# A change to a kernel

A Trainium2 kernel in raw Bass. Each change is traced through the code before it is run; then its result is given, and at the end why.

## The inputs

From the reference program:

~~~python
D_MODEL = 1024
BATCH = 1
SEQ = 256
DEPTH = 2
N_MIXERS = 2
N_CONV_LAYERS = (DEPTH + 1) // 2
N_ATTN_LAYERS = DEPTH // 2
N_HEADS = 16
HEAD_DIM = D_MODEL // N_HEADS
MOBA_BLOCK = 256
MOBA_TOP_K = 3
Q_CHUNK = 64
CONV_WIDTH = 31
D_FF = 4 * D_MODEL
N_MOD = 6
EPS = 1e-6
GRID_W = 64
CTX_LEN = 256
CHUNK = 128
A_WIDTH = 2 * D_MODEL
A_GROUPS = 8
A_GW = A_WIDTH // A_GROUPS
HEAD_DIM_2 = 64
N_HEADS_2 = D_MODEL // HEAD_DIM_2
N_KV_HEADS = N_HEADS_2 // 4
GQA_GROUP = N_HEADS_2 // N_KV_HEADS
B_WIDTH = N_HEADS_2 * HEAD_DIM_2
KV_WIDTH = N_KV_HEADS * HEAD_DIM_2
WINDOW = 128
ATT_BLOCK = 128
BAND = ATT_BLOCK + 2 * WINDOW
ROPE_AXIS_DIM = HEAD_DIM_2 // 2
ROPE_BASE = 10000.0
LN_EPS = 1e-5
NEG_INF = -1e30
_drawn_inputs = setup_inputs
def setup_inputs(seed=0):
    out = dict(first_inputs(seed))
    for name, value in second_inputs(seed + 1).items():
        if name != "x":
            out[name + "_2"] = value
    return out
def setup_inputs(seed=0):
    import zlib
    import numpy as np
    out = dict(_drawn_inputs(seed))
    spreads = {}
    factors = {'conv_b_in': 8.0,
     'conv_dw_b': 7.645,
     'conv_ln_b': 8.0,
     'conv_b_out': 8.0,
     'attn_q_norm_g': 8.0,
     'attn_k_norm_g': 6.382,
     'ctx_2': 8.0,
     'c_ctx_2': 4.108,
     'ada_b_2': 8.0,
     'ln_b_2': 4.027,
     'a_ln_g_2': 8.0,
     'a_ln_b_2': 8.0,
     'a_b_s_2': 8.0,
     'b_w_in_2': 2.703,
     'b_sink_2': 64.0,
     'b_w_out_2': 2.768}
    for name, (base, spread) in spreads.items():
        noise = np.random.default_rng([zlib.crc32(name.encode()), seed]).standard_normal(out[name].shape)
        drawn = base * np.exp(spread * noise) if base else spread * noise
        out[name] = __import__('jax').numpy.asarray(drawn.astype(out[name].dtype))
    for name, factor in factors.items():
        out[name] = (out[name] * factor).astype(out[name].dtype)
    return out
~~~

## The kernel

This version passes the check below. Parts that the changes do not touch are left out, as marked.

~~~python
import math
from contextlib import ExitStack
import numpy as np
import concourse.bass as bass
from concourse import mybir
P = 128
D = 1024
KT = D // P
T = 256
UC = 256
UNIT = KT * UC
RING = 4
SPLITS = 2
PAIRS = 3
HEADS = 16
# ... lines 16 to 18 left out
SHIFTS = 4
STEPS = 8
CHANS = P // SHIFTS
REACH = T + SHIFTS * (STEPS - 1)
DIAGS = 2 * STEPS * SHIFTS
# ... lines 24 to 36 left out
UNITS = []
for j in range(4):
    UNITS += [("conv_a", j), ("conv_g", j)]
CONV_OUT = len(UNITS)
# ... lines 41 to 43 left out
QKV = len(UNITS)
UNITS += [("q", j) for j in range(4)] + [("k", j) for j in range(4)] + [("v", j) for j in range(4)]
WO = len(UNITS)
# ... lines 47 to 57 left out
MIX_B = len(UNITS)
UNITS += [("b_q", j) for j in range(4)] + [("b_z", 0), ("b_z", 1), ("b_k", 0)]
UNITS += [("b_z", 2), ("b_z", 3), ("b_v", 0)]
B_OUT = len(UNITS)
UNITS += [("b_out", j) for j in range(4)]
NW = len(UNITS)
VECTORS = [(block, layer, part) for block, parts in ((1, 6), (2, 3)) for layer in range(2)
           for part in range(parts)]
VEC = {v: i for i, v in enumerate(VECTORS)}
MOD_BEFORE = [0] * NW
# ... lines 68 to 74 stand in the diff
    46, 47, 48, 49, 50, 51, 52, 53,
    55, 56, 62, 64,
# ... lines 77 to 85 left out
WHERE = []
BESIDE = {}
_done = len(FIRST_CHUNKS)
for s in range(NW):
# ... lines 90 to 95 left out
    WHERE.append(len(STREAM))
    STREAM.append(("w", s))
    if two_rows:
        assert len(two_rows) == 1
        BESIDE[s] = len(STREAM)
        STREAM += two_rows
NS = len(STREAM)
EARLY = FIRST_UNITS + 1
PLACES = RING + 2
def place(n):
    return n if n < EARLY else n - EARLY + RING if n < EARLY + 2 else (n - 2) % RING
# ... lines 107 to 114 stand in the diff
def mod_ops(vi):
    block, layer, part = VECTORS[vi]
# ... lines 117 to 121 left out
def consumed(n):
    return n + 1 - FIRST_UNITS
# ... lines 124 to 130 left out
JOINED += [B_OUT, B_OUT + 1, B_OUT + 2]
ON_X = ("w2", "wo", "b_out")
DRAINED = []
ACT_DONE = {}
X_DONE = {}
_n = {"act": 0, "dve": 0, "x": 0, "value": 0, "sum": 0}
for w, u in enumerate(UNITS):
# ... lines 138 to 140 left out
    else:
        _n[who] += 4 * (u[1] % 2) if u[0] == "a_v" else UPDATES.get(u[0], 1)
        ACT_DONE[w], X_DONE[w] = _n["act"], _n["x"]
# ... lines 144 to 155 left out
AHEAD = {MLP0 + 1: 1, QKV + 1: 0, MLP1 + 1: 1, MIX_B + 1: 2}
BEHIND = (WO + 1, B_OUT + 1)
# ... lines 158 to 200 left out
def build(nc, stream, first_in, cols_in, cond_in, const_in, x_in, ctx_in, ws_in, bs_in, out):
    with ExitStack() as ctx:
        def sb(name, shape, dt=F32):
            return ctx.enter_context(nc.sbuf_tensor(name, shape, dt))
        def sem(name):
            return ctx.enter_context(nc.semaphore(name))
# ... lines 207 to 213 left out
        V = sb("V", [P, 8192])
        HT = sb("HT", [P, KT * T])
        cond = sb("cond", [P, 2, D])
# ... lines 217 to 225 left out
        GX = sb("GX", [P, 1024])
# ... lines 227 to 239 left out
        sm = sb("sm", [P, 3, 12])
        prod = ctx.enter_context(nc.psum_tensor("prod", [P, PAIRS, 1024], F32))
# ... lines 242 to 258 left out
        by_head = SM[:, 0, 0:KT * HEADS]
        spread = GX[0:HEADS, :]
        rk = SM[0:HEADS, 0, T:2 * T]
        rq = rows[0:HEADS, 0, :]
# ... lines 263 to 267 left out
        U = V[:, 0:KT * (T + PAD)].rearrange("p (k t) -> p k t", k=KT)
        CV = V[:, 2304:2304 + 2048].rearrange("p (k t) -> p k t", k=KT)
        TS = V[:, 4352:4352 + 2048].rearrange("p (k t) -> p k t", k=KT)
        Q = V[:, 0:2048].rearrange("p (k t) -> p k t", k=KT)
        K1 = V[:, 2048:4096].rearrange("p (k t) -> p k t", k=KT)
        V1 = V[:, 4096:6144].rearrange("p (t c) -> p t c", t=2)
        VA = V[:, :].rearrange("p (t c) -> p t c", t=4)
        K2 = V[:, 2048:3072].rearrange("p (k t) -> p k t", k=2)
        V2 = V[:, 3072:4096].rearrange("p (t c) -> p t c", t=4)
# ... lines 277 to 283 left out
        SZ = V[:, 4096:6144].rearrange("p (k t) -> p k t", k=KT)
        H2 = V[:, 6144:8192].rearrange("p (k t) -> p k t", k=KT)
        H = HT[:, :].rearrange("p (k t) -> p k t", k=KT)
        GU = [HT[:, 0:1024], GX[:, :]]
        TZ = HT[:, 1024:2048]
# ... lines 289 to 293 left out
        cond_2 = V[:, 6144:6144 + 2 * D].rearrange("p (i d) -> p i d", i=2)
        cond_t = V[:, 2304:2304 + 2 * D].rearrange("p (i d) -> p i d", i=2)
# ... lines 296 to 302 stand in the diff
        first_at += [flat[:, D * i:D * (i + 1)] for i in range(2)]
        first_at += [m[:, :, :].rearrange("p a b -> p (a b)") for m in (WS, BS, SM)] + [GX[:, :]]
        cond_row = cond[0:1, 1, :]
# ... lines 306 to 312 stand in the diff
              cond[:, :, :].rearrange("p b n -> p (b n)")[:, 0:3 * 513].rearrange("p (b n) -> p b n", b=3)]
        PT2 = V[:, 6144:8192].rearrange("p (o b n) -> p o b n", o=2, b=2)
# ... lines 315 to 359 left out
        drained = {"act": sem("drained_act"), "dve": sem("drained_dve"), "x": x_updated,
                   "value": sem("drained_values"),
                   "sum": sem("blocks_summed")}
        block_copied = sem("block_copied")
        x_scaled = sem("x_scaled")
# ... lines 365 to 371 stand in the diff
        gate_sigmoid = sem("gate_sigmoid")
        silu_done = sem("silu_done")
# ... lines 374 to 415 left out
        pair_exp = sem("pair_exp")
        pair_inverse = sem("pair_inverse")
        scaled_dve = sem("scaled_dve")
        scaled_pool = sem("scaled_pool")
        pair_turned = sem("pair_turned")
        pair_copied = sem("pair_copied")
# ... lines 422 to 427 left out
        def pair(w):
            return prod[:, w % PAIRS, :]
        def conv_bank(j):
            if j == 3:
                return tiles(CONV_OUT - 1, T)
            bank = prod[:, 2, 0:2 * T] if j == 2 else misc[:, j, :]
            return bank.rearrange("p (i t) -> p i t", i=2)
        def halves(w):
            if w in AHEAD:
                if AHEAD[w] == 2:
                    return XH[:, :, T:2 * T], XL[:, :, T:2 * T]
                c = UNIT * AHEAD[w]
# ... lines 440 to 443 left out
        def value_bank(c, t):
            if c % 2:
# ... lines 446 to 452 stand in the diff
        def tiles(w, n):
            return pair(w).rearrange("p (i t) -> p i t", i=2)[:, :, 0:n]
        A_OUT_2 = UNITS.index(("a_out", 1, 0))
        @block.sync
        def _(sp):
# ... lines 458 to 471 left out
            for n in range(FIRST_UNITS, NS):
                if EARLY <= n < EARLY + 2:
                    sp.wait_ge(first_dotted, n)
                elif EARLY + 2 <= n < EARLY + 2 + FIRST_UNITS:
                    sp.wait_ge(unit_done, n - EARLY - 1)
                elif n == EARLY + 2 + FIRST_UNITS:
                    sp.wait_ge(unit_consumed, consumed(FIRST_UNITS))
                elif n > EARLY + 2 + FIRST_UNITS:
                    sp.wait_ge(unit_consumed, consumed(n - RING))
                sp.dma_start(places[PLACE[n]], stream[n]).then_inc(slot_loaded[PLACE[n]], 16)
                if n == WHERE[MLP0 + 20]:
                    sp.wait_ge(acts_lo, SET[2])
                    sp.dma_start(cond_2, cond_in[:, 1:3, :]).then_inc(cond_loaded, 16)
                if n == WHERE[MLP1 + RING]:
                    sp.wait_ge(acts_lo, SET[5])
                    sp.dma_start(C[:, :, :], ctx_in).then_inc(ctx_loaded, 16)
                if n == WHERE[MLP0 + 4]:
                    sp.wait_ge(conv_summed, 4)
# ... lines 490 to 508 left out
        def _(act):
            A = nc.scalar.activation
            def split_hi(w):
                n = WHERE[w]
                act.wait_ge(slot_loaded[PLACE[n]], 16 * LOADS[n])
                if w >= FIRST_UNITS + SPLITS:
                    act.wait_ge(unit_done, w - 4 if w in AHEAD else w - SPLITS + 1)
                A(halves(w)[0], places[PLACE[n]].rearrange("p (k c) -> p k c", k=KT),
                  ACT.Copy).then_inc(weight_hi, 1)
# ... lines 518 to 538 left out
                        .then_inc(acts_hi, 1)
            def modulated_hi(m, src, c, which):
# ... lines 541 to 554 stand in the diff
                    A(CV[:, 2 * j + i, :], conv_bank(j)[:, i, :], ACT.Identity,
                      bias=cl("conv_dw_b", 2 * j + i)).then_inc(conv_copied, 1)
            def copy_block(w):
# ... lines 558 to 567 left out
                A(dst, tiles(w, 2 * T)[:, :, T:2 * T], ACT.Copy).then_inc(block_copied, 1)
            def gelu_values(w, places):
                c = UNITS[w][1] // 2
                for n in places:
# ... lines 572 to 576 left out
                    A(VA[:, t, 512 * c:512 * (c + 1)], value_bank(c, t), ACT.Gelu_apprx_tanh)\
                        .then_inc(drained["value"], 1)
            def drain(w):
# ... lines 580 to 585 left out
                elif w in JOINED:
                    act.wait_ge(drained["sum"], DRAINED[w][1])
# ... lines 588 to 592 left out
                if kind == "conv_g":
                    j = u[1]
                    for i in range(2):
                        if j >= 1:
                            act.wait_ge(drained["dve"], DRAINED[w - 2][1])
                        A(EV[:, j % 2, i * T:(i + 1) * T], tiles(w, T)[:, i, :], ACT.Sigmoid,
                          bias=cl("conv_b_in", 8 + 2 * j + i)).then_inc(gate_sigmoid, 1)
                elif kind == "conv_out":
                    j = u[1]
                    act.wait_ge(mod_step, MOD_DONE[2])
                    if j < 2:
                        act.wait_ge(drained["dve"], DRAINED[CONV_OUT - 1][1])
# ... lines 605 to 613 left out
                elif kind == "w1":
# ... lines 615 to 620 left out
                    A(ei, ei if w in JOINED else tiles(w, T), ACT.Relu).then_inc(drained["act"], 1)
                    act.wait_ge(drained["act"], ACT_DONE[w])
                    A(ei, ei, ACT.Square).then_inc(f_sq, 1)
                    act.wait_ge(f_sq, f + 1)
                    A(F_hi[:, u[2] % 2, 2 * u[3]:2 * u[3] + 2, :], ei, ACT.Copy).then_inc(f_hi, 1)
                elif kind in ("q", "k"):
# ... lines 627 to 630 left out
                    A(sq[:, 2 * j:2 * j + 2, :], dst[:, 2 * j:2 * j + 2, :] if w in JOINED else tiles(w, T),
                      ACT.Square).then_inc(drained["act"], 1)
                elif kind == "v":
                    j = u[1]
                    A(V1[:, :, UC * j:UC * (j + 1)],
                      pair(w)[:, 0:2 * UC].rearrange("p (t c) -> p t c", t=2), ACT.Copy)\
                        .then_inc(drained["act"], 1)
# ... lines 638 to 643 left out
                elif kind == "a_u":
# ... lines 645 to 647 left out
                    A(GU[j % 2], pair(w), ACT.Gelu_apprx_tanh).then_inc(drained["act"], 1)
                elif kind == "a_z":
# ... lines 650 to 656 left out
                    A(G_hi[:, 2 * (j % 4):2 * (j % 4) + 2, :], GU[j % 2].rearrange("p (i t) -> p i t", i=2),
                      ACT.Copy).then_inc(g_hi, 1)
                elif kind == "b_k":
                    A(K2[:, :, :], tiles(w, 2 * T), ACT.Copy).then_inc(drained["act"], 1)
                elif kind == "b_v":
                    A(V2[:, :, :], pair(w).rearrange("p (t c) -> p t c", t=4), ACT.Copy)\
                        .then_inc(drained["act"], 1)
                elif kind == "b_q":
                    j = u[1]
                    A(Q[:, 2 * j:2 * j + 2, :], tiles(w, T), ACT.Copy).then_inc(drained["act"], 1)
                elif kind == "b_z":
                    j = u[1]
                    if j >= 2:
                        act.wait_ge(drained["dve"], DRAINED[UNITS.index(("b_z", j - 2))][1])
# ... lines 671 to 687 left out
            def attention_1(a, b):
                for p in range(a, b):
                    if 5 <= p < KT + 5:
                        k = p - 5
                        act.wait_ge(alibi_out, k + 1)
                        A(XH[:, k, 0:T], misc[:, k % 2, 0:T], ACT.Copy).then_inc(acts_hi, 1)
                    def exponents(off):
                        b = p % 3
                        for t, (a, c) in enumerate(((0, P), (P, 3 * P))):
                            i = 2 * off + t
                            act.wait_ge(alibi_max, 4 * p + i + 1)
                            A(S1[off][:, b, a:c], S1[off][:, b, a:c], ACT.Exp,
                              bias=sm[:, b, i:i + 1], scale=-1.0,
                              accum_out=sm[:, b, 4 + i:5 + i]).then_inc(alibi_exp, 1)
                    if p < KT:
                        exponents(0)
                    if 2 <= p < KT + 2:
                        h = p - 2
                        act.wait_ge(alibi_turned, 2 * h + 1)
                        A(PT1[0][:, h % 2, :], prod[:, 1, 0:3 * P], ACT.Copy).then_inc(alibi_copied_act, 1)
                    if p < KT:
                        exponents(1)
                    if p == KT + 2:
                        split_hi(WO + 1)
            def roped_tiles_hi(a, b):
                for n in range(a, b):
# ... lines 714 to 719 stand in the diff
                        roped_tiles_hi(4, 5)
                    if p >= 6 and p % 2 == 0:
# ... lines 722 to 727 stand in the diff
                            act.wait_ge(pair_max, 2 * p + off + 1)
# ... lines 729 to 740 stand in the diff
                if n in (MLP0, QKV, MLP1):
                    i, s, shift = {MLP0: (2, 2, 3), QKV: (3, 3, 6), MLP1: (4, 5, 9)}[n]
# ... lines 743 to 745 left out
                elif n == CONV_OUT:
# ... lines 747 to 750 left out
                    for k in range(KT + 1):
# ... lines 752 to 755 left out
                        if k >= 1:
                            act.wait_ge(silu_done, k)
                            A(XH[:, k - 1, 0:T], TS[:, k - 1, :], ACT.Copy).then_inc(acts_hi, 1)
                elif n == WO:
                    attention_1(2, KT + 5)
                elif n == MIX_A:
                    act.wait_ge(row_sums, 1)
                    act.wait_ge(f_lo, 32)
                    A(RSB, misc[:, :, :].rearrange("p a (b c) -> p (a b) c", c=P), ACT.Copy)\
                        .then_inc(row_copied, 1)
                    act.wait_ge(acts_lo, SET[8])
                    A(X[:, :, :], X[:, :, :], ACT.Copy, scale=ALPHA).then_inc(x_scaled, 1)
                elif n == MIX_B:
# ... lines 769 to 771 left out
                    A(rows[:, 2, :], rs_row(5), ACT.Copy).then_inc(rs_copied, 1)
                elif n == B_OUT:
                    attention_2(2, HEADS + 5)
# ... lines 775 to 777 left out
            A(cond[:, 0, :], pair(2), ACT.Copy).then_inc(cond_ready, 1)
            act.wait_ge(params_loaded, 32)
            A(beta_x[:, :], cl("ln_b_2", 0, 8), ACT.Copy, scale=ALPHA).then_inc(beta_ready, 1)
# ... lines 781 to 785 left out
            for q in range(4):
# ... lines 787 to 792 left out
                A(XH[:, 2 * q:2 * q + 2, 0:T], H[:, 2 * q:2 * q + 2, :], ACT.Copy).then_inc(acts_hi, 2)
            split_hi(FIRST_UNITS)
            for s in range(FIRST_UNITS, NW + 2):
# ... lines 796 to 799 left out
                if s == WO + 1:
                    attention_1(0, 2)
# ... lines 802 to 814 stand in the diff
                if s + 1 in AHEAD:
# ... lines 816 to 820 left out
                if s >= 2 and s - 2 not in JOINED and s - 1 != A_OUT_2 and UNITS[s - 2][0] != "conv_g":
                    drain(s - 2)
# ... lines 823 to 828 stand in the diff
                    act.wait_ge(cond_loaded, 32)
                    A(cond_t, cond_2, ACT.Sigmoid).then_inc(cond_sigmoid, 1)
# ... lines 831 to 846 left out
                if s == CTX_AT + 4:
                    act.wait_ge(acts_lo, SET[7])
                    A(C[:, :, :], C[:, :, :], ACT.Copy, scale=ALPHA).then_inc(x_scaled, 1)
# ... lines 850 to 856 left out
                if s == NW:
# ... lines 858 to 867 left out
        def _(pool):
            scale = nc.gpsimd.tensor_scalar
            def set_sink(p):
                for off in range(2):
                    h = head_of(p // 2, off)
                    scale(S2[off][:, p % 3, 512:513], cl("sink", h), -1.0, None, ALU.mult)\
                        .then_inc(sink_set, 1)
            pool.wait_ge(params_loaded, 32)
            scale(neg_sink[:, :], cl("sink", 0, HEADS), -1.0, None, ALU.mult).then_inc(sink_negated, 1)
# ... lines 877 to 886 stand in the diff
                    m = S1[1][:, p % 3, a:c]
                    scale(m, m, sm[:, p % 3, 10 + t:11 + t], None, ALU.mult).then_inc(alibi_scaled_pool, 1)
# ... lines 889 to 892 left out
            for p in range(HEADS):
                pool.wait_ge(pair_inverse, p + 1)
                m = S2[1][:, p % 3, 0:512]
                scale(m, m, sm[:, p % 3, 5:6], None, ALU.mult).then_inc(scaled_pool, 1)
                if p + 3 < HEADS:
                    set_sink(p + 3)
        @block.vector
        def _(dve):
            vec = nc.vector
            stt, ts, tt = vec.scalar_tensor_tensor, vec.tensor_scalar, vec.tensor_tensor
            count = {"x": 0, "mod": 0, "dots": 0}
            def split_lo(w):
                n = WHERE[w]
                hi, lo = halves(w)
                split = w if w in AHEAD else w + 2 if w + 1 in AHEAD else w + 1
                dve.wait_ge(weight_hi, split - FIRST_UNITS)
                ins = tt(lo, places[PLACE[n]].rearrange("p (k c) -> p k c", k=KT),
                         hi.bitcast(F32), ALU.subtract)
                if w in AHEAD:
                    assert WHERE[w] == WHERE[w - 1] + 1
                    ins.then_inc(ahead_split, 1)
                    dve.wait_ge(ahead_split, sorted(AHEAD).index(w) + 1)
                else:
                    ins.then_inc(unit_consumed, 2 if w + 1 in AHEAD else 1)
# ... lines 917 to 920 left out
            def dots(n, pieces=(0, 1)):
                _, vi, quarter = STREAM[n]
                block_no = VECTORS[vi][0]
                dve.wait_ge(slot_loaded[PLACE[n]], 16 * LOADS[n])
                got = dot[:, vi % 2]
                if quarter == 0 and vi >= 2 and 0 in pieces:
                    dve.wait_ge(mod_step, MOD_DONE[vi - 2])
                for i in pieces:
                    k = 2 * quarter + i
                    w = places[PLACE[n]][:, i * D:(i + 1) * D]
                    if block_no == 2:
                        vec.tensor_tensor_reduce(scrap, w, cond[:, 0, :], 1.0, 0.0, ALU.mult, ALU.add,
                                                 got[:, 0, k:k + 1]).then_inc(dot_done, 1)
                        dve.wait_ge(dot_done, count_dots())
                        ins = vec.tensor_tensor_reduce(w, w, cond[:, 1, :], 1.0, 0.0, ALU.mult, ALU.add,
                                                       got[:, 1, k:k + 1])
                    else:
                        ins = vec.tensor_tensor_reduce(w, w, cond[:, 0, :], 1.0, 0.0, ALU.mult, ALU.add,
                                                       got[:, 0, k:k + 1])
                    if i == 1:
                        ins.then_inc(unit_consumed, 1)
                if n == LAST_CHUNK[vi] and 1 in pieces:
                    finish_vector(vi)
# ... lines 944 to 1018 left out
            def centre(n, src):
# ... lines 1020 to 1022 left out
                ts(mu, bank[:, T:2 * T], 1.0 / D, None, ALU.mult).then_inc(mean_ready, 1)
# ... lines 1024 to 1026 left out
            def take_first_mean(n, src, count):
                dve.wait_ge(first_summed, FIRST_INDEX[n] + 1)
                ts(first_mu, misc[:, 0, T:2 * T], 1.0 / (P * FIRST_MEAN[n]), None, ALU.mult).then_inc(mean_ready, 1)
# ... lines 1030 to 1042 left out
            def take_rest_mean(n, src, eps):
# ... lines 1044 to 1051 left out
                ts(token_rs[:, :], misc[:, 0, 0:2], 1.0 / D, eps, ALU.mult, ALU.add).then_inc(var_prep, 1)
                dve.wait_ge(rest_turned, m + 1)
                ts(mean, prod[:, RS_PAIR[n], 0:2], 1.0 / D, None, ALU.mult).then_inc(var_prep, 1)
# ... lines 1055 to 1060 left out
                stt(out=token_rs[:, :], in0=prod[:, RS_PAIR[n], 512:514], scalar=1.0 / D, in1=less,
                    op0=ALU.mult, op1=ALU.add).then_inc(var_prep, 1)
                dve.wait_ge(var_prep, done + 5)
                vec.reciprocal(token_rs[:, :], token_rs[:, :]).then_inc(var_prep, 1)
# ... lines 1065 to 1071 left out
            def variance(n, eps):
# ... lines 1073 to 1078 left out
                ts(var, bank, 1.0 / D, eps, ALU.mult, ALU.add).then_inc(var_prep, 1)
                dve.wait_ge(var_prep, VAR_DONE[n] - 1)
                vec.reciprocal(var, var).then_inc(var_prep, 1)
            def build_blocks(j):
                if j == 0:
                    dve.wait_ge(late_loaded, 32)
# ... lines 1085 to 1091 stand in the diff
            def scale_tile(n, k, src, dst, gain):
                if n in FIRST_MEAN:
# ... lines 1094 to 1110 left out
            def modulate_and_split(s, m, src, c, first, a):
                for k in range(a, a + 3):
                    if k < a + 2:
                        ts(H[:, k, :], src[:, k, :], mod2[:, 1, m, k:k + 1],
# ... lines 1115 to 1120 left out
            def join(w):
# ... lines 1122 to 1127 left out
                tt(dst, tiles(w, T), dst, ALU.add).then_inc(drained["sum"], 1)
            def drain(w, parts=(0, 1)):
# ... lines 1130 to 1135 left out
                if kind == "conv_g":
# ... lines 1137 to 1144 left out
                    ins.then_inc(drained["dve"], 1)
# ... lines 1146 to 1158 left out
                elif kind in ("w2", "wo", "b_out"):
# ... lines 1160 to 1162 left out
                    for i in range(2):
# ... lines 1164 to 1168 left out
                        if w in JOINED:
                            dve.wait_ge(drained["sum"], DRAINED[w][1])
# ... lines 1171 to 1187 left out
                elif kind == "a_v":
# ... lines 1189 to 1192 left out
                    for n, t in enumerate(value_order(c)):
                        dve.wait_ge(drained["value"], 4 * c + n + 1)
# ... lines 1195 to 1227 left out
                elif kind == "b_z":
# ... lines 1229 to 1232 left out
                    tt(SZ[:, 2 * j:2 * j + 2, :], tiles(w, T), ei, ALU.mult)\
                        .then_inc(drained["dve"], 1)
# ... lines 1235 to 1256 left out
            def qk_norm(w):
                if w == QKV + 4:
                    dve.wait_ge(q_sum, 1)
                    ts(rq, misc[0:HEADS, 0, 0:T], 1.0 / DH, EPS, ALU.mult, ALU.add).then_inc(q_prep, 1)
                    dve.wait_ge(q_prep, 1)
                    vec.reciprocal(rq, rq).then_inc(q_prep, 1)
                if w == QKV + 5:
                    dve.wait_ge(q_rstd, 1)
                    ts(rq, rq, slopes, None, ALU.mult).then_inc(q_prep, 1)
# ... lines 1266 to 1272 left out
                if w == QKV + 8:
                    dve.wait_ge(k_sum, 1)
                    ts(rk, misc[0:HEADS, 0, 0:T], 1.0 / DH, EPS, ALU.mult, ALU.add).then_inc(k_prep, 1)
                    dve.wait_ge(k_prep, 1)
                    vec.reciprocal(rk, rk).then_inc(k_prep, 1)
# ... lines 1278 to 1285 left out
            def norm_values():
                dve.wait_ge(v_stats, 16)
                for t in range(4):
                    vec.bn_aggr(mv[:, t, :], bst[:, t, :, :]).then_inc(v_prep, 1)
                dve.wait_ge(v_prep, 4)
                ts(vr[:, :], mv[:, :, 1], LN_EPS, None, ALU.add).then_inc(v_prep, 1)
                dve.wait_ge(v_prep, 5)
                vec.reciprocal(vr[:, :], vr[:, :]).then_inc(v_prep, 1)
# ... lines 1294 to 1297 left out
            def mix_values(j):
# ... lines 1299 to 1312 left out
                dve.wait_ge(drained["act"], ACT_DONE[w])
                g = GU[j % 2]
                tt(g, g, SM[:, :, :].rearrange("p i t -> p (i t)"), ALU.mult).then_inc(g_dve, 1)
            def mix_gates(j, w):
# ... lines 1317 to 1319 left out
                ts(TZ, TZ, 0.5, 0.5, ALU.mult, ALU.add).then_inc(g_dve, 1)
                dve.wait_ge(g_dve, n + 6)
                tt(TZ, pair(w), TZ, ALU.mult).then_inc(drained["dve"], 1)
                dve.wait_ge(drained["dve"], DRAINED[w][1])
# ... lines 1324 to 1329 left out
            def attention_1(a, b):
                dve.wait_ge(params_loaded, 112)
                for p in range(a, b):
                    def maxima(off):
                        b = p % 3
                        slope = 2.0 ** (-8.0 * (2 * p + off + 1) / HEADS)
                        for t, (a, c) in enumerate(((0, P), (P, 3 * P))):
                            i = 2 * off + t
                            vec.tensor_tensor_reduce(
                                S1[off][:, b, a:c], score_pair(p)[:, 512 * off + a:512 * off + c],
                                alibi[:, a:c], -slope, 3.0e38, ALU.add, ALU.min,
                                sm[:, b, i:i + 1]).then_inc(alibi_max, 1)
# ... lines 1342 to 1353 left out
                    if 1 <= p <= KT:
                        e = (p - 1) % 3
                        dve.wait_ge(alibi_exp, 4 * p)
                        vec.reciprocal(sm[:, e, 8:12], sm[:, e, 4:8]).then_inc(alibi_inverse, 1)
                        dve.wait_ge(alibi_inverse, p)
                        for t, (a, c) in enumerate(((0, P), (P, 3 * P))):
                            m = S1[0][:, e, a:c]
                            ts(m, m, sm[:, e, 8 + t:9 + t], None, ALU.mult).then_inc(alibi_scaled_dve, 1)
                    if 2 <= p < KT + 2:
                        h = p - 2
# ... lines 1364 to 1372 stand in the diff
                        if p >= 3:
                            dve.wait_ge(pair_turned, 2 * (p - 3) + 2)
                        for off in range(2):
                            h = head_of(k, off)
                            vec.tensor_tensor_reduce(
# ... lines 1378 to 1390 stand in the diff
                        k = (p - 5) // 2
                        dve.wait_ge(pair_out, 2 * (k + 1))
# ... lines 1393 to 1398 left out
            def boundary(n):
# ... lines 1400 to 1405 left out
                elif n == CONV_OUT:
# ... lines 1407 to 1412 left out
                    dve.wait_ge(conv_summed, 3)
# ... lines 1414 to 1422 left out
                    dve.wait_ge(conv_summed, 4)
# ... lines 1424 to 1446 left out
                elif n == B_OUT:
                    attention_2(2, HEADS + 5)
# ... lines 1449 to 1464 left out
            vec.memset(U[:, :, 0:PAD], 0.0).then_inc(padded, 1)
# ... lines 1466 to 1468 left out
            split_lo(FIRST_UNITS)
            at = FIRST_UNITS
            for s in range(FIRST_UNITS, NW + 2):
# ... lines 1472 to 1476 left out
                if s == WO + 1:
                    attention_1(0, 2)
# ... lines 1479 to 1495 stand in the diff
                    drain(s - 3)
                if s >= 2 and not early and (s - 2 not in JOINED or UNITS[s - 2][0] != "w1"):
                    drain(s - 2)
                if s + 2 in AHEAD:
                    split_lo(s + 2)
                if s in (3, 5, 7):
# ... lines 1502 to 1510 stand in the diff
                if s == MIX_B:
                    add_squares(5, (0, 1))
                if s == NW:
# ... lines 1514 to 1528 left out
                if s > 1 and s - 1 in FIRST_OF_SET:
# ... lines 1530 to 1532 left out
                    if s in BEHIND:
# ... lines 1534 to 1551 left out
        def _(pe):
# ... lines 1553 to 1560 left out
            def token_columns(n):
# ... lines 1562 to 1570 left out
                for b in range(2):
                    ins = column(prod[:, RS_PAIR[n], 0:2], rest, b, True, True)
                ins.then_inc(rest_turned, 1)
                pe.wait_ge(sq_ready, 8 * (n + 1))
                for b in range(2):
                    ins = column(prod[:, RS_PAIR[n], 512:514], H[:, KT - 1, :], b, True, True)
# ... lines 1577 to 1601 left out
            def spread_rstd(n):
                pe.wait_ge(rstd_ready, n + 1)
                for b in range(2):
                    ins = mm(rs_row(n)[:, P * b:P * (b + 1)], token_rs[:, b:b + 1].broadcast_to([P, P]),
                             ident, start=True, stop=True)
# ... lines 1607 to 1620 stand in the diff
                ins.then_inc(conv_summed, 1)
            def conv_sums(j):
# ... lines 1623 to 1641 left out
            def unit(w):
                u = UNITS[w]
                kind = u[0]
                pe.wait_ge(unit_consumed, consumed(WHERE[w]))
                if w == FIRST_UNITS:
                    pe.wait_ge(acts_lo, KT)
                if w >= PAIRS and kind != "a_v":
# ... lines 1649 to 1651 left out
                    pe.wait_ge(drained[who], n)
# ... lines 1653 to 1666 left out
                if kind == "a_v":
# ... lines 1668 to 1673 left out
                    for t, k in order:
                        if h == 0 and k == 0:
                            if c >= 2:
                                pe.wait_ge(drained["value"], 4 * (c - 2) + value_order(c - 2).index(t) + 1)
                            elif c == 1 and t >= 2:
                                pe.wait_ge(row_copied, 1)
                            else:
                                who, n = DRAINED[MIX_A - (1 if c else 2 if t >= 2 else 3)]
                                pe.wait_ge(drained[who], n)
# ... lines 1683 to 1730 left out
            def after(w):
                kind = UNITS[w][0]
                if w == QKV + 4:
                    pe.wait_ge(params_loaded, 112)
                    pe.wait_ge(drained["act"], ACT_DONE[QKV + 3])
# ... lines 1736 to 1751 left out
                if w == QKV + 8:
                    pe.wait_ge(drained["act"], ACT_DONE[QKV + 7])
# ... lines 1754 to 1780 left out
                if kind == "b_z":
                    j = UNITS[w][1]
                    pe.wait_ge(drained["act"], ACT_DONE[MIX_B + j])
# ... lines 1784 to 1787 left out
                    if j == 2:
                        pe.wait_ge(drained["act"], ACT_DONE[UNITS.index(("b_k", 0))])
# ... lines 1790 to 1792 left out
            def attention_1(start, end):
                for p in range(start, end):
                    if p < KT:
                        if p % 2 == 0:
                            pe.wait_ge(k_final, p // 2 + 1)
                        if p < 2:
                            pe.wait_ge(drained["act"], ACT_DONE[WO - 3 + p])
# ... lines 1800 to 1808 left out
                    if 2 <= p < KT + 2:
                        h = p - 2
                        if p == 2:
                            pe.wait_ge(drained["act"], ACT_DONE[WO - 1])
                        for off in range(2):
# ... lines 1814 to 1816 left out
                            for c in range(3):
                                o = 512 * off + P * c
                                ins = nc.tensor.transpose(prod[:, 1, o:o + P],
# ... lines 1820 to 1835 left out
            def attention_2(start, end):
                for p in range(start, end):
                    if p < HEADS:
# ... lines 1839 to 1846 stand in the diff
                            pe.wait_ge(roped_lo, 4 if p == 0 else 5)
                        for term in range(3):
# ... lines 1849 to 1852 left out
                                ins = mm(score_pair(p)[:, 512 * off:512 * (off + 1)], q, key,
                                         start=(term == 0), stop=(term == 2))
# ... lines 1855 to 1860 stand in the diff
                                pe.wait_ge(pair_copied, 2 * (h - 1) + off + 1)
                            for c in range(4):
                                o = 512 * off + P * c
                                ins = nc.tensor.transpose(prod[:, 1, o:o + P],
                                                          S2[off][:, h % 3, P * c:P * (c + 1)], ident)
                            ins.then_inc(pair_turned, 1)
                    if p >= 3:
                        h = p - 3
                        k, t = h // 2, h % 2
                        pe.wait_ge(pair_copied, 2 * (h + 1))
                        if k >= 2:
                            pe.wait_ge(o_gated, k - 1)
                        for c in range(4):
                            for off in range(2):
                                g = 2 * (k // 4) + off
                                ins = mm(misc[64 * off:64 * off + DH, k % 2, P * t:P * (t + 1)],
                                         V2[:, c, DH * g:DH * (g + 1)],
                                         PT2[:, off, h % 2, P * c:P * (c + 1)],
                                         start=(c == 0), stop=(c == 3))
                        ins.then_inc(pair_out, 1)
            def boundary(n):
# ... lines 1882 to 1884 left out
                elif n == CONV_OUT:
# ... lines 1886 to 1958 left out
    A = 2 * D
# ... lines 1960 to 2080 left out
~~~

## The check

Each version is built for the chip and then run in the instruction-level simulator with its race detector on. The run must end, and the outputs must be finite and agree with the reference within bounds. A version can fail by a data race, a semaphore race, a deadlock, NaN or inf, wrong values, a read of memory that it has not written, or a refusal by the build. The simulator fills memory that was never written with NaN and refuses most reads of bytes that still belong to an earlier tile.

## Change 1, to the kernel above

~~~diff
--- before.py
+++ after.py
@@ -68,7 +68,7 @@
 FIRST_UNITS = 3
 FIRST_CHUNKS = [(part, q) for q in range(4) for part in (1, 0)]
 for s in (
-    6, 6, 7, 7, 8, 8, 8, 9, 9, 10, 10, 11,
+    6, 6, 7, 7, 8, 8, 8, 8, 8, 9, 10, 11,
     14, 15, 17, 19,
     21, 23, 25, 27, 29, 31, 33, 35,
     37, 39, 41, 42,
@@ -107,8 +107,7 @@
 PLACE = [place(n) for n in range(NS)]
 LOADS = [sum(1 for m in range(n + 1) if PLACE[m] == PLACE[n]) for n in range(NS)]
 LAST_CHUNK = {c[1]: n for n, c in enumerate(STREAM) if c[0] == "mod"}
-BY_DMA = [(a, g) for a in (0, 1) for g in range(SHIFTS)][:8]
-BY_ACT_COPY = [(a, g) for a in range(SHIFTS) for g in range(SHIFTS) if (a, g) not in BY_DMA]
+BY_DMA = [(a, 0) for a in range(SHIFTS)]
 BLOCK_2 = VEC[2, 0, 0]
 COND_2_AT = STREAM.index(("mod", BLOCK_2, 0))
 COND_2_UNIT = STREAM[COND_2_AT - 1][1]
@@ -296,7 +295,7 @@
         scrap = rows[:, 0:2, :].rearrange("p a t -> p (a t)").bitcast(mybir.dt.bfloat16)
         flat = C[:, :, :].rearrange("p k t -> p (k t)")
         DG = [m.rearrange("p (n c) -> p n c", n=DIAGS)
-              for m in (flat, V[:, 4352:4352 + DIAGS * CHANS], HT[:, :], flat)]
+              for m in (flat, V[:, 4352:4352 + DIAGS * CHANS], HT[:, :], V[:, 4352:4352 + DIAGS * CHANS])]
         places = [raw[:, i, :] for i in range(RING)] + [V[:, 2304:4352], V[:, 4352:6400]]
         first_at = [raw[:, RING - 1, D * i:D * (i + 1)] for i in range(2)]
         first_at += [V[:, D * i:D * (i + 1)] for i in range(8)]
@@ -306,7 +305,9 @@
         w8, b8, s8 = [m[:, :, :].rearrange("p a b -> p (a b)") for m in (WS, BS, SM)]
         U4 = [[m[:, c:c + 2 * REACH].rearrange("p (i x) -> p i x", i=2) for m, c in places]
               for places in (((V, 6400), (V, 6400 + 2 * REACH), (V, 6400 + 4 * REACH), (GX, 0)),
-                             ((w8, 0), (b8, 0), (s8, 0), (cond[:, 1, :], 0)))]
+                             ((w8, 0), (b8, 0), (s8, 0), (cond[:, 1, :], 0)),
+                             ((V, 6400), (V, 6400 + 2 * REACH), (V, 6400 + 4 * REACH), (GX, 0)),
+                             ((flat, 0), (flat, 2 * REACH), (flat, 4 * REACH), (cond[:, 1, :], 0)))]
         S1 = [m[:, 0:3 * 384].rearrange("p (b n) -> p b n", b=3) for m in (flat, HT)]
         PT1 = [m[:, 1152:1152 + 2 * 384].rearrange("p (b n) -> p b n", b=2) for m in (flat, HT)]
         S2 = [flat[:, 0:3 * 513].rearrange("p (b n) -> p b n", b=3),
@@ -365,7 +366,7 @@
         x_restored = sem("x_restored")
         diag_ready = sem("diag_ready")
         shifted_act = sem("shifted_act")
-        u_shifted = [sem(f"u_shifted{b}") for b in range(2)]
+        u_shifted = [sem(f"u_shifted{j}") for j in range(4)]
         conv_summed = sem("conv_summed")
         conv_copied = sem("conv_copied")
         padded = sem("padded")
@@ -446,7 +447,7 @@
                 return prod[:, 1, 512 * t:512 * (t + 1)] if t < 2 else misc[:, t - 2, :]
             return prod[:, 2 if t < 2 else 0, 512 * (t % 2):512 * (t % 2 + 1)]
         def shifted(j, a, g):
-            return (U4[j % 2][g][CHANS * a:CHANS * (a + 1), :, :],
+            return (U4[j][g][CHANS * a:CHANS * (a + 1), :, :],
                     U[CHANS * g:CHANS * (g + 1), 2 * j:2 * j + 2, a:a + REACH])
         def score_pair(p):
             return prod[:, 0 if p % 2 else 2, :]
@@ -541,14 +542,16 @@
                 for k in which:
                     A(XH[:, k, c:c + T], src[:, k, :], ACT.Identity, bias=mod2[:, 0, m, k:k + 1],
                       scale=mod2[:, 1, m, k:k + 1]).then_inc(acts_hi, 1)
-            def shift_copies(j):
+            def shift_copies(j, groups=(1, 2, 3)):
                 act.wait_ge(drained["dve"], DRAINED[2 * j + 1][1])
                 if j >= 2:
-                    act.wait_ge(conv_summed, j - 1)
-                for a, g in BY_ACT_COPY:
-                    to, of = shifted(j, a, g)
-                    ins = A(to, of, ACT.Copy)
-                ins.then_inc(shifted_act, 1)
+                    act.wait_ge(conv_summed, 2 if 3 in groups and j == 3 else 1)
+                for g in groups:
+                    for a in range(SHIFTS):
+                        to, of = shifted(j, a, g)
+                        ins = A(to, of, ACT.Copy)
+                if 3 in groups:
+                    ins.then_inc(shifted_act, 1)
             def conv_copy(j):
                 act.wait_ge(conv_summed, j + 1)
                 for i in range(2):
@@ -714,6 +717,11 @@
                     src, hi, _ = ROPED[n]
                     act.wait_ge(roped, 3 * (n + 1))
                     A(hi, src, ACT.Copy).then_inc(roped_hi, 1)
+            def copy_turned(h):
+                for off in range(2):
+                    act.wait_ge(pair_turned, 2 * h + off + 1)
+                    A(PT2[:, off, h % 2, :], prod[:, 1, 512 * off:512 * (off + 1)], ACT.Copy)\
+                        .then_inc(pair_copied, 1)
             def attention_2(a, b):
                 for p in range(a, b):
                     if p == 2:
@@ -722,6 +730,8 @@
                         k = (p - 6) // 2
                         act.wait_ge(o_gated, k + 1)
                         A(XH[:, k, 0:T], H[:, k, :], ACT.Copy).then_inc(acts_hi, 1)
+                    if p == 2:
+                        copy_turned(0)
                     if p < HEADS:
                         b = p % 3
                         for off in range(2):
@@ -729,12 +739,8 @@
                             act.wait_ge(sink_set, 2 * p + off + 1)
                             A(S2[off][:, b, :], S2[off][:, b, :], ACT.Exp, bias=sm[:, b, off:off + 1],
                               scale=-1.0, accum_out=sm[:, b, 2 + off:3 + off]).then_inc(pair_exp, 1)
-                    if 2 <= p < HEADS + 2:
-                        h = p - 2
-                        for off in range(2):
-                            act.wait_ge(pair_turned, 2 * h + off + 1)
-                            A(PT2[:, off, h % 2, :], prod[:, 1, 512 * off:512 * (off + 1)], ACT.Copy)\
-                                .then_inc(pair_copied, 1)
+                    if 3 <= p < HEADS + 2:
+                        copy_turned(p - 2)
                     if p == HEADS + 2:
                         split_hi(B_OUT + 1)
             def boundary(n):
@@ -802,13 +808,13 @@
                 if s == B_OUT + 1:
                     attention_2(0, 2)
                 if s == 7:
-                    shift_copies(1)
+                    shift_copies(1, (1, 2))
                 if s == CONV_OUT + 1:
+                    shift_copies(3, (1, 2))
                     split_hi(CONV_OUT)
-                    split_hi(CONV_OUT + 1)
-                    shift_copies(3)
+                    shift_copies(3, (3,))
                     conv_copy(1)
-                if FIRST_UNITS < s < NW and s not in AHEAD and s not in BEHIND and s not in (CONV_OUT, CONV_OUT + 1):
+                if FIRST_UNITS < s < NW and s not in AHEAD and s not in BEHIND and s != CONV_OUT:
                     split_hi(s)
                 if s + 2 in AHEAD:
                     split_hi(s + 2)
@@ -823,6 +829,7 @@
                 if s == 5:
                     shift_copies(0)
                 if s == 7:
+                    shift_copies(1, (3,))
                     conv_copy(0)
                     shift_copies(2)
                 if s == COND_2_UNIT - 3:
@@ -877,10 +884,10 @@
             for j in range(4):
                 pool.wait_ge(drained["dve"], DRAINED[2 * j + 1][1])
                 if j >= 2:
-                    pool.wait_ge(conv_summed, j - 1)
+                    pool.wait_ge(conv_summed, 1)
                 for a, g in BY_DMA:
                     to, of = shifted(j, a, g)
-                    nc.gpsimd.dma_start(to, of).then_inc(u_shifted[j % 2], 16)
+                    nc.gpsimd.dma_start(to, of).then_inc(u_shifted[j], 16)
             for p in range(KT):
                 pool.wait_ge(alibi_inverse, p + 1)
                 for t, (a, c) in enumerate(((0, P), (P, 3 * P))):
@@ -1085,7 +1092,7 @@
                 if j == 1:
                     dve.wait_ge(unit_consumed, consumed(EARLY + 1))
                 if j == 3:
-                    dve.wait_ge(conv_summed, 1)
+                    dve.wait_ge(conv_summed, 2)
                 taps = cl("conv_dw", DIAGS * j, DIAGS)
                 tt(DG[j], block_mask.unsqueeze(1).broadcast_to([P, DIAGS, CHANS]),
                    taps.unsqueeze(2).broadcast_to([P, DIAGS, CHANS]), ALU.mult).then_inc(diag_ready, 1)
@@ -1364,9 +1371,18 @@
                         dve.wait_ge(alibi_turned, 2 * h + 2)
                         vec.tensor_copy(PT1[1][:, h % 2, :], prod[:, 1, 512:512 + 3 * P])\
                             .then_inc(alibi_copied_dve, 1)
+            def scale_even(p):
+                e = (p - 1) % 3
+                dve.wait_ge(pair_exp, 2 * p)
+                vec.reciprocal(sm[:, e, 4:6], sm[:, e, 2:4]).then_inc(pair_inverse, 1)
+                dve.wait_ge(pair_inverse, p)
+                m = S2[0][:, e, 0:512]
+                ts(m, m, sm[:, e, 4:5], None, ALU.mult).then_inc(scaled_dve, 1)
             def attention_2(a, b):
                 dve.wait_ge(sink_negated, 1)
                 for p in range(a, b):
+                    if p == 2:
+                        scale_even(2)
                     if p < HEADS:
                         k, t, b = p // 2, p % 2, p % 3
                         dve.wait_ge(pair_scored, p + 1)
@@ -1378,13 +1394,8 @@
                                 S2[off][:, b, 0:512], score_pair(p)[:, 512 * off:512 * (off + 1)],
                                 window[:, t, :], -SCALE, neg_sink[:, h:h + 1], ALU.add, ALU.min,
                                 sm[:, b, off:off + 1]).then_inc(pair_max, 1)
-                    if 1 <= p <= HEADS:
-                        e = (p - 1) % 3
-                        dve.wait_ge(pair_exp, 2 * p)
-                        vec.reciprocal(sm[:, e, 4:6], sm[:, e, 2:4]).then_inc(pair_inverse, 1)
-                        dve.wait_ge(pair_inverse, p)
-                        m = S2[0][:, e, 0:512]
-                        ts(m, m, sm[:, e, 4:5], None, ALU.mult).then_inc(scaled_dve, 1)
+                    if 1 <= p <= HEADS and p != 2:
+                        scale_even(p)
                     if p == 2:
                         roped_tiles_lo(4, 5)
                     if p >= 5 and p % 2 == 1:
@@ -1479,17 +1490,20 @@
                 if s == B_OUT + 1:
                     attention_2(0, 2)
                 if s == CONV_OUT + 1:
+                    dots(at)
+                    at += 2
                     build_blocks(3)
                     split_lo(CONV_OUT)
                 if s < NW:
-                    while at < WHERE[s]:
+                    while at < WHERE[s] - (s == CONV_OUT):
                         dots(at)
                         at += 1
                     if s in BESIDE:
                         dots(BESIDE[s], (0,))
                     if s > FIRST_UNITS and s not in AHEAD and s not in BEHIND and s != CONV_OUT:
                         split_lo(s)
-                    at += 2 if s in BESIDE else 1
+                    if s != CONV_OUT:
+                        at += 2 if s in BESIDE else 1
                 if s - 2 in JOINED:
                     join(s - 2)
                 if s - 3 in JOINED and UNITS[s - 3][0] == "w1":
@@ -1502,9 +1516,6 @@
                     build_blocks((s - 3) // 2)
                 if s in BESIDE:
                     dots(BESIDE[s], (1,))
-                if s == CONV_OUT + 1:
-                    dots(at)
-                    at += 1
                 if s == COND_2_UNIT - 1:
                     dve.wait_ge(mod_step, MOD_DONE[BLOCK_2 - 1])
                     silu_cond(2, cond[:, :, :], cond_2, cond_t)
@@ -1607,14 +1618,14 @@
                 ins.then_inc(rstd_spread, 1)
             def conv(j):
                 pe.wait_ge(diag_ready, j + 1)
-                pe.wait_ge(u_shifted[j % 2], 16 * len(BY_DMA) * (j // 2 + 1))
+                pe.wait_ge(u_shifted[j], 16 * len(BY_DMA))
                 pe.wait_ge(shifted_act, j + 1)
                 for i in range(2):
                     for q in range(STEPS):
                         for g in range(SHIFTS):
                             ins = mm(conv_bank(j)[CHANS * g:CHANS * (g + 1), i, :],
                                      DG[j][:, SHIFTS * (STEPS * i + q) + g, :],
-                                     U4[j % 2][g][:, i, SHIFTS * q:SHIFTS * q + T],
+                                     U4[j][g][:, i, SHIFTS * q:SHIFTS * q + T],
                                      start=(q == 0), stop=(q == STEPS - 1), skip_group_check=True)
                     if j == 3 and i == 0:
                         ins.then_inc(conv_half, 1)
@@ -1839,8 +1850,6 @@
                         k, t = p // 2, p % 2
                         if p < 2:
                             pe.wait_ge(drained["dve"], DRAINED[B_OUT - 3 + p][1])
-                        if p == 2:
-                            pe.wait_ge(drained["act"], ACT_DONE[B_OUT - 1])
                         if p >= 2:
                             pe.wait_ge(pair_max, 2 * (p - 2) + 2)
                         if p in (0, 2 * (KT - 2)):
@@ -1855,6 +1864,8 @@
                         ins.then_inc(pair_scored, 1)
                     if 2 <= p < HEADS + 2:
                         h = p - 2
+                        if h == 0:
+                            pe.wait_ge(drained["act"], ACT_DONE[B_OUT - 1])
                         for off in range(2):
                             pe.wait_ge(scaled_pool if off else scaled_dve, h + 1)
                             if h >= 1:
~~~

### Trace

1. Hunks in order.
 - Chunk list: five chunks before unit 8, one each before 9, 10, 11; still 12 in that row.
 - `BY_DMA`: group 0 at all four shifts; `BY_ACT_COPY` goes.
 - `DG[3]`: from `flat` to `V[4352:6400]`, which is also `DG[1]`.
 - `U4`: four entries; `U4[2]` repeats `U4[0]`, and `U4[3]` is `flat` plus `cond[:,1,:]`.
 - `u_shifted`: one semaphore per j, two more in all; `shifted` indexes by j.
 - `shift_copies`: takes groups; counts `shifted_act` only with group 3; the calls at s=7 and s=9 are split.
 - ACT `attention_2`: `copy_turned(0)` moves before the exponents of p=2.
 - `split_hi(9)` leaves the special block.
 - Pool waits `conv_summed` 1 for j>=2.
 - `build_blocks(3)` waits 2.
 - DVE `attention_2`: `scale_even(2)` moves before the maxima of p=2.
 - DVE loop: one chunk before unit 8 moves to the start of s=9, and the trailing dot goes.
 - PE `conv`: new waits and `U4[j]`.
 - PE `attention_2`: the wait on `ACT_DONE[B_OUT-1]` moves from p==2 scoring to the h==0 transposes.

2. Sizes. REACH = 256 + 28 = 284, so a group takes 568 columns. `flat` holds 2048 and its last group ends at 1704. The V groups end at 6400 + 1704 = 8104 of 8192. `cond[:,1,:]` has 1024. `DG` is 64*32 = 2048, which fits 4352 to 6400. U reads end at 3 + 284 = 287 within each tile; U fills columns 0 to 2296 (2296/8 = 287). Everything fits.

3. Does any shifted copy overwrite live data?
 - `U4[2]` over `U4[0]`: the reader is conv(0), and both writers wait for `conv_summed` 1.
 - `U4[3]` groups 0 to 2 over `flat`, which is `DG[0]`: the reader is conv(0); Pool waits 1, and ACT for groups (1, 2) waits `2 if 3 in groups and j == 3 else 1`, which gives 1. That is enough.
 - `U4[3]` group 3 over `U4[1]` group 3 in `cond[:,1,:]`: that call has groups (3,), so it waits 2, and conv(1) is finished.
 - `DG[3]` over `DG[1]`: `dve.wait_ge(conv_summed, 2)` covers it.
 PE matmuls complete in program order, and the increment is on the last matmul, so each count covers its conv.

4. Coverage of (a, g): DMA gives (0..3, 0), ACT gives (0..3, 1..3), 16 in all. Conv j waits `u_shifted[j]` for 16*4 = 64. Four DMAs share that semaphore, but only the full total is awaited, so the Trainium skill's DMA page, which warns about intermediate counts, is satisfied. `shifted_act` rises once per j, in the order 0, 1, 2, 3 (s=5; s=7 group 3; s=7; s=9). The increment sits on the last group-3 copy, and ScalarE is a strict FIFO. Groups 1 and 2 go earlier on that queue, to be counted by a later ACT instruction's completion. The PSUM page states strict FIFO for ScalarE, so completion follows that order. For j=1 the two calls are separated by other ACT work, which does not change that order.

5. Stream counts. With units 3 to 5 at n=3 to 5, chunks 6 and 7, unit 6 at 8, chunks 9 and 10, and unit 7 at 11, the five chunks are 12 to 16 and unit 8 is 17. At s=8, `while at < WHERE[s] - (s == CONV_OUT)` dots 12 to 15; `at` stays 16. At s=9, `dots(16)`, `at += 2` gives 18, `split_lo(8)` consumes 17, the loop dots 18, and `split_lo(9)` takes 19. Consumption stays in stream order. Loading 17 needs 13 consumed, done at s=8; 20 needs 16, done at s=9. Whether unit 8 has a `BESIDE` row rests on omitted lines; the `at += 2` agrees with none. Chunk 16 opens vector 4 and waits `MOD_DONE[2]`; vector 2's last chunk is 10, dotted at s=7.

6. Can s=9 deadlock? ACT now runs `shift_copies(3, (1, 2))` before `split_hi(8)`, and the copies wait `drained["dve"]` for unit 7. DVE runs `split_lo(8)`, which needs `split_hi(8)`. If DVE drained unit 7 only at the printed `drain(s - 2)`, after `split_lo(8)`, the two would wait on each other. The printed line has `not early`, and `early` is set in omitted lines at the top of the loop body. A drain there would precede the new block. The deferral of chunk 16 points that way: between the dots of s=8 and `dots(at)` at s=9, little else printed would be hoisted past it. ACT also leaves conv_g out of its own `drain(s - 2)`. This stays the open point, not closed by a printed line.

7. Other waits at s=9. `build_blocks(3)` needs conv(1): its diagonals come at s=5, and ACT finishes its copies at s=7 after unit 3's drain. Neither needs DVE's s=9. `split_hi` still goes 8 then 9, so the `weight_hi` counts 6 and 7 hold; `split_hi(9)` now follows `conv_copy(1)`, which needs conv(1) only.

8. Does anything write V[4352:6400] while conv(3) reads `DG[3]`? TS lies there. The CONV_OUT boundary waits `conv_summed` 3, then 4, with lines between left out. The scaled tiles need the variance of all eight, hence conv(3); `take_first_mean(n, src, count)` takes no separate destination. A TS write between the waits is unlikely, though unseen.

9. `attention_2`. Scores use `prod` 2 for even p and 0 for odd, transposes use `prod[:, 1]`. The p<2 waits name the drains of B_OUT-3 and B_OUT-2 for pairs 2 and 0, so B_OUT-1 lies in pair 1. Its wait now stands right before the first write of pair 1, and also before V2 is read at p=3. Scoring at p=2 touches pair 2 only, guarded by `pair_max` 2.

10. Order at p=2. ACT waits `pair_turned` 1, which PE gives after `scaled_dve` 1 and `scaled_pool` 1, both following `scale_even(1)` at p=1. DVE's `scale_even(2)` waits `pair_exp` 4, given by ACT at p=1. No cycle arises. ACT copies h=0 at p=2, then h=1 to 15 for p=3 to 17; DVE scales 1, 2, 3 to 16. Every count is met once. Buffer 1 is scaled while maxima(2) fills buffer 2.

11. Weighing. All printed guards match the new sharing. The riskiest new access is `DG[3]` over `DG[1]`, closed by `dve.wait_ge(conv_summed, 2)`. The remaining doubt is the cycle of step 6, with a race on TS a distant second. The forecast is a pass, with deadlock the likeliest alternative.

Verdict before the run: it passes the check (chance of passing: 72 in 100).

### Result

The version passed the check. It also gave the right result on a Trainium2 chip.

## Why change 1 passed

A near version failed with a semaphore race:

~~~text
SemaphoreRace: Pool (I-2211) increments semaphore 175:u_shifted1 from 64 to 80 and is not ordered after PE (I-5058)'s wait for it >= 64, which can be met by Pool (I-2199) (incremented it to 16), Pool (I-2200) (incremented it to 32), Pool (I-2201) (incremented it to 48), Pool (I-2202) (incremented it to 64) and also by Pool (I-2200) (incremented it to 32), Pool (I-2201) (incremented it to 48), Pool (I-2202) (incremented it to 64) and this update: on hardware the wait may pass after either.
~~~

From that version to this one:

~~~diff
--- before.py
+++ after.py
@@ -367,5 +367,5 @@
         diag_ready = sem("diag_ready")
         shifted_act = sem("shifted_act")
-        u_shifted = [sem(f"u_shifted{b}") for b in range(2)]
+        u_shifted = [sem(f"u_shifted{j}") for j in range(4)]
         conv_summed = sem("conv_summed")
         conv_copied = sem("conv_copied")
@@ -888,5 +888,5 @@
                 for a, g in BY_DMA:
                     to, of = shifted(j, a, g)
-                    nc.gpsimd.dma_start(to, of).then_inc(u_shifted[j % 2], 16)
+                    nc.gpsimd.dma_start(to, of).then_inc(u_shifted[j], 16)
             for p in range(KT):
                 pool.wait_ge(alibi_inverse, p + 1)
@@ -1619,5 +1619,5 @@
             def conv(j):
                 pe.wait_ge(diag_ready, j + 1)
-                pe.wait_ge(u_shifted[j % 2], 16 * len(BY_DMA) * (j // 2 + 1))
+                pe.wait_ge(u_shifted[j], 16 * len(BY_DMA))
                 pe.wait_ge(shifted_act, j + 1)
                 for i in range(2):
~~~

The easiest place to break is the Pool's early start on block 3. For j >= 2 the Pool waits, besides the drain of unit 2j+1, only `pool.wait_ge(conv_summed, 1)`, so the DMAs of j=3 may be issued once unit 7 is drained and conv(0) is done, while conv(1) may not yet have passed its own wait.

With two semaphores, `u_shifted[j % 2]` gave j=1 and j=3 the same one. The near version's message shows the result: PE's wait on `u_shifted1` for >= 64 could be met by four increments 16, 32, 48, 64, or by the last three of them plus the update from 64 to 80. That update is the first DMA of j=3, since j=1 makes only the first four increments, so the wait could pass with one DMA of j=1 not landed. The rule comes from the message; the skill's DMA page warns likewise that DMAs in flight on one semaphore can fill each other's count.

j=0 and j=2 share too, but there `conv_summed` 1 puts j=2 after conv(0). In the earlier passing kernel `conv_summed, j - 1` made j=3 wait for 2, so conv(1) came first.

Here `then_inc(u_shifted[j], 16)` and `pe.wait_ge(u_shifted[j], 16 * len(BY_DMA))` give each block its own count: four DMAs make 64, and nothing else raises it. The memory side holds because j=3's group 0 goes to `flat`, last read by conv(0) as `DG[0]`.

The trace in hindsight. The forecast was right. Step 4 decided it: "Conv j waits `u_shifted[j]` for 16*4 = 64". It did not say that Pool's weaker wait would let j=3 fill j=1's count if the two shared a semaphore, so the real risk was met only in part; step 3 closed the memory side.

Step 10 is false in "`pair_turned` 1, which PE gives after `scaled_dve` 1 and `scaled_pool` 1": with off=0 PE waits only for `scaled_dve` 1; `scaled_pool` 1 gates `pair_turned` 2. The absence of a cycle is unaffected.

Steps 6 and 8 rested on left-out lines. The run ended and no race was reported, so in the simulator neither the feared cycle at s=9 nor a race on TS occurred; the chip run gave the right result.

To carry over. When a wait that kept a producer one round behind is weakened, check whether the DMA rounds now in flight together share a completion semaphore, since a later round's increments can meet an earlier round's wait.
